# A change to a kernel

A Trainium2 kernel in raw Bass for eight cores. Each change is traced through the code before it is run; then its result is given, and at the end why.

## The inputs

From the reference program:

~~~python
D_MODEL = 2048
BATCH = 1
SEQ = 256
DEPTH = 1
CHUNK = 64
Q_BLOCK = 128
EPS = 1e-6
MLA_HEADS = 8
MLA_NOPE = 128
MLA_ROPE = 64
MLA_V = 128
MLA_Q_LORA = 512
MLA_KV_LORA = 512
ROPE_THETA = 10000.0
MLA_WIDTH = MLA_HEADS * MLA_V
POOL_WINDOWS = (2, 4, 8, 16)
POOL_GROUPS = 4
POOL_GROUP_W = 256
POOL_WIDTH = POOL_GROUPS * POOL_GROUP_W
GLA_HEADS = 4
GLA_DK = 128
GLA_DV = 256
GLA_GATE_RANK = 16
GLA_GATE_TAU = 16.0
GLA_QK_WIDTH = GLA_HEADS * GLA_DK
GLA_WIDTH = GLA_HEADS * GLA_DV
N_BRANCH = 3
BRANCH_WIDTH = 1024
SPLIT_SIZES = (MLA_Q_LORA, MLA_KV_LORA, MLA_ROPE, MLA_WIDTH,
               POOL_WIDTH, POOL_WIDTH,
               GLA_QK_WIDTH, GLA_QK_WIDTH, GLA_WIDTH,
               GLA_GATE_RANK, GLA_WIDTH,
               N_BRANCH * D_MODEL)
N_IN = sum(SPLIT_SIZES)
kernel_name = "hybrid_mla_pool_gla_gated_merge"
_drawn_inputs = setup_inputs
def setup_inputs(seed: int = 0) -> dict:
    key = jax.random.key(seed)
    ks = jax.random.split(key, 16)
    f32 = jnp.float32
    def nrm(k, shape, fan_in):
        return jax.random.normal(k, shape, f32) * (fan_in ** -0.5)
    def gain(k, shape):
        return 1.0 + 0.02 * jax.random.normal(k, shape, f32)
    return {
        "x": jax.random.normal(ks[0], (BATCH, SEQ, D_MODEL), f32),
        "positions": jnp.broadcast_to(jnp.arange(SEQ, dtype=jnp.int32)[None, :], (BATCH, SEQ)),
        "norm_g": gain(ks[1], (DEPTH, D_MODEL)),
        "w_in": nrm(ks[2], (DEPTH, D_MODEL, N_IN), D_MODEL),
        "b_merge": 0.02 * jax.random.normal(ks[3], (DEPTH, N_BRANCH, D_MODEL), f32),
        "mla_q_norm": gain(ks[4], (DEPTH, MLA_Q_LORA)),
        "mla_kv_norm": gain(ks[5], (DEPTH, MLA_KV_LORA)),
        "mla_w_uq": nrm(ks[6], (DEPTH, MLA_Q_LORA, MLA_HEADS * (MLA_NOPE + MLA_ROPE)), MLA_Q_LORA),
        "mla_w_ukv": nrm(ks[7], (DEPTH, MLA_KV_LORA, MLA_HEADS * (MLA_NOPE + MLA_V)), MLA_KV_LORA),
        "pool_w": nrm(ks[8], (DEPTH, POOL_GROUPS, POOL_GROUP_W, POOL_GROUP_W), POOL_GROUP_W),
        "pool_scale": gain(ks[9], (DEPTH, POOL_WIDTH)),
        "gla_w_gate": nrm(ks[10], (DEPTH, GLA_GATE_RANK, GLA_QK_WIDTH), GLA_GATE_RANK),
        "gla_b_gate": 0.02 * jax.random.normal(ks[11], (DEPTH, GLA_QK_WIDTH), f32),
        "gla_norm": gain(ks[12], (DEPTH, GLA_WIDTH)),
        "w_branch": nrm(ks[13], (DEPTH, N_BRANCH, BRANCH_WIDTH, D_MODEL), BRANCH_WIDTH),
        "w_out": nrm(ks[14], (DEPTH, D_MODEL, D_MODEL), D_MODEL),
        "final_norm": gain(ks[15], (D_MODEL,)),
    }
def setup_inputs(seed=0):
    import zlib
    import numpy as np
    out = dict(_drawn_inputs(seed))
    spreads = {}
    factors = {'norm_g': 3.685,
     'b_merge': 8.0,
     'mla_q_norm': 50.145,
     'mla_kv_norm': 48.646,
     'pool_scale': 95.559,
     'gla_b_gate': 41.222,
     'gla_norm': 200.0,
     'final_norm': 20.689}
    for name, (base, spread) in spreads.items():
        noise = np.random.default_rng([zlib.crc32(name.encode()), seed]).standard_normal(out[name].shape)
        drawn = base * np.exp(spread * noise) if base else spread * noise
        out[name] = __import__('jax').numpy.asarray(drawn.astype(out[name].dtype))
    for name, factor in factors.items():
        out[name] = (out[name] * factor).astype(out[name].dtype)
    return out
~~~

## The kernel

This version passes the check below. Parts that the changes do not touch are left out, as marked.

~~~python
from contextlib import ExitStack
import numpy as np
import concourse.bass as bass
from concourse import mybir
from concourse.alu_op_type import AluOpType as ALU
ACT = mybir.ActivationFunctionType
F32 = mybir.dt.float32
I32 = mybir.dt.int32
AX_X = mybir.AxisListType.X
CORES = 8
P = 128
D = 2048
SEQ = 256
TB = SEQ // P
OWN = SEQ // CORES
# ... lines 16 to 18 left out
HEADS, NOPE, ROPE, DV = 8, 128, 64, 128
HALF = ROPE // 2
QW = NOPE + ROPE
LORA = 512
G_HEADS, G_DK, G_DV, G_RANK, G_TAU = 4, 128, 256, 16, 16.0
WINDOWS = (2, 4, 8, 16)
GROUPS = 4
WIDTH = 1024
NEG = -1e30
KT = D // P
LT = LORA // P
NCOL = 512
SMALL = ROPE + G_RANK
C_Q, C_KV, C_KROPE, C_ZA = 0, LORA, 2 * LORA, 2 * LORA + ROPE
C_UB = C_ZA + WIDTH
C_ZB = C_UB + WIDTH
C_QC = C_ZB + WIDTH
C_VC = C_QC + 2 * LORA
C_LR = C_VC + WIDTH
C_ZC = C_LR + G_RANK
C_GATES = C_ZC + WIDTH
# ... lines 40 to 50 stand in the diff
def _all(name):
# ... lines 52 to 59 stand in the diff
    places, room_after, head = [], [], 0
    for s, size in enumerate(sizes):
        if head + size > RING:
# ... lines 63 to 69 left out
K_ID, K_FREQ, K_CAUSAL = 0, P, P + HALF
K_BAND = K_CAUSAL + TB * OWN
K_END = K_BAND + P
R_BIAS, R_FNORM, R_POOL, R_GLA = 0, 3 * NCOL, 4 * NCOL, 4 * NCOL + 256
R_END = R_GLA + 256
# ... lines 75 to 105 left out
    tok = token_order(core)
    return np.where(tok // CHUNK <= tok[-1] // CHUNK, 0.0, NEG).astype(np.float32)[None]
def trunk_kernel(nc, x, positions, consts, mask, rows, spread, gains, gate_w, small_w, w_in, mla_w_uq, mla_w_ukT, mla_w_uv,
# ... lines 109 to 116 stand in the diff
        "last": w_out[D - 2 * P:D, :].rearrange("(p t) n -> p t n", t=2),
    }
    for n in range(3):
        source[f"branch{n}"] = w_branch[n].rearrange("(k p t) n -> p k (t n)", p=P, t=2)
    with ExitStack() as ctx:
        def sb(name, shape, dt=F32):
            return ctx.enter_context(nc.sbuf_tensor(name, shape, dt))[tuple(slice(None) for _ in shape)]
        def sem(name):
            return ctx.enter_context(nc.semaphore(name))
        ring = sb("ring", [P, RING])
        x_tok = sb("x_tok", [P, TB, D])
        h_all = sb("h_all", [P, KT * SEQ])
        hT = h_all.rearrange("p (k t) -> p k t", k=KT)
        h_own = sb("h_own", [P, KT, OWN])
        mixT = sb("mixT", [P, KT * P])
        poolT = mixT.rearrange("p (k t) -> p k t", k=KT)
        k_dec = mixT[:, 0:G_HEADS * SEQ].rearrange("p (h t) -> p h t", h=G_HEADS)
        glaT = h_all[:, 0:KT * P].rearrange("p (k t) -> p k t", k=KT)
        merged, mergedT = (h_all[:, KT * P + n * NCOL:KT * P + (n + 1) * NCOL] for n in range(2))
        head_mem = sb("head_mem", [P, 4 * WIDTH])
        row_in, spread_in = head_mem[0:G4, 0:R_END], head_mem[0:G4, R_END:R_END + P]
        q_lat, q_latT, mix_latT, soft = (head_mem[:, n * WIDTH:(n + 1) * WIDTH] for n in range(4))
        gates = [head_mem[:, n * NCOL:(n + 1) * NCOL] for n in range(3)]
        q_lat = q_lat.rearrange("p (m c) -> p m c", m=2)
# ... lines 141 to 148 stand in the diff
        logit = sb("logit", [P, G_HEADS, SEQ])
        scan_mem = sb("scan_mem", [P, G_HEADS * SEQ])
        bcum = scan_mem.rearrange("p (h t) -> p h t", h=G_HEADS)
# ... lines 152 to 155 left out
        row_all = sb("row_all", [P, R_END])
        gain = sb("gain", [P, KT + 2 * LT + G_HEADS])
        w_gate = sb("w_gate", [G_RANK, G_HEADS * G_DK])
        pos = sb("pos", [P, 3], I32)
        pos_f = sb("pos_f", [P, 4])
        ones = sb("ones", [P, SEQ])
# ... lines 162 to 164 left out
        k_rope, q_rope = sb("k_rope", [P, 2, 2, HALF]), sb("q_rope", [P, 2, 2, HALF])
        krT, lrT = sb("krT", [ROPE, SEQ]), sb("lrT", [G_RANK, SEQ])
        cq_tok, cqT = sb("cq_tok", [P, P]), sb("cqT", [P, LT, OWN])
        q_tok = sb("q_tok", [P, 2, QW])
# ... lines 169 to 179 stand in the diff
        same_token = sb("same_token", [P, OWN])
        token_sum = sb("token_sum", [P, P])
        stat = sb("stat", [P, 48])
        ident, freq = const[:, K_ID:K_ID + P], const[:, K_FREQ:K_FREQ + HALF]
        causal = const[:, K_CAUSAL:K_BAND].rearrange("p (b i) -> p b i", b=TB)
        bandT = const[:, K_BAND:K_END]
        g_norm, g_q, g_kv, b_gate = gain[:, 0:KT], gain[:, KT:KT + LT], gain[:, KT + LT:KT + 2 * LT], gain[:, KT + 2 * LT:]
# ... lines 187 to 193 left out
        bank = [ctx.enter_context(nc.psum_tensor(f"bank{k}", [P, NCOL], F32))[:, :] for k in range(8)]
        slot_landed = [sem(f"slot_landed{k}") for k in range(LANDINGS)]
        x_landed = [sem(f"x_landed{k}") for k in range(TB)]
        slot_used, const_landed, rows_landed = (sem("slot_used"), sem("const_landed"), sem("rows_landed"))
        gains_landed, pos_landed, gate_w_landed = (sem("gains_landed"), sem("pos_landed"), sem("gate_w_landed"))
        mask_landed, stored, same_done = (sem("mask_landed"), sem("stored"), sem("same_done"))
        token_sum_done, pool_const, ones_set = (sem("token_sum_done"), sem("pool_const"), sem("ones_set"))
# ... lines 201 to 203 left out
        pool_mixed, poolT_done, za_done, zb_silu = (sem("pool_mixed"), sem("poolT_done"), sem("za_done"), sem("zb_silu"))
        zb_done, zc_silu, zc_done, angle_step = (sem("zb_done"), sem("zc_silu"), sem("zc_done"), sem("angle_step"))
        angle_done, trig_done, c_ssq, c_ms = (sem("angle_done"), sem("trig_done"), sem("c_ssq"), sem("c_ms"))
        c_rstd, c_done, kr_done, rope_part = (sem("c_rstd"), sem("c_done"), sem("kr_done"), sem("rope_part"))
        k_rope_done, kr_turned, krT_done, lrT_done = (sem("k_rope_done"), sem("kr_turned"), sem("krT_done"), sem("lrT_done"))
        ckv_turned, ckvT_done, q_ssq, q_summed = (sem("ckv_turned"), sem("ckvT_done"), sem("q_ssq"), sem("q_summed"))
        q_ms, q_rstd, cq_done, cq_turned = (sem("q_ms"), sem("q_rstd"), sem("cq_done"), sem("cq_turned"))
        cqT_done, q_done, q_rope_done, q_turned = (sem("cqT_done"), sem("q_done"), sem("q_rope_done"), sem("q_turned"))
        qT_done, logit_ready, logit_done, soft_arg = (sem("qT_done"), sem("logit_ready"), sem("logit_done"), sem("soft_arg"))
# ... lines 213 to 215 left out
        q_lat_turned, q_latT_low, q_latT_high = (sem("q_lat_turned"), sem("q_latT_low"), sem("q_latT_high"))
        lat_mixed, mix_latT_done, scores_ready = (sem("lat_mixed"), sem("mix_latT_done"), sem("scores_ready"))
        scores_done, peak_done, probs_done, inv_done = (sem("scores_done"), sem("peak_done"), sem("probs_done"), sem("inv_done"))
        probs_turned, probsT_done, ya_done = (sem("probs_turned"), sem("probsT_done"), sem("ya_done"))
        ya_turned, yaT_done, pooled_done = (sem("ya_turned"), sem("yaT_done"), sem("pooled_done"))
        pooled_turned, pooledT_done, yb_done = (sem("pooled_turned"), sem("pooledT_done"), sem("yb_done"))
        yb_turned, ybT_done, qc_done, k_dec_done = (sem("yb_turned"), sem("ybT_done"), sem("qc_done"), sem("k_dec_done"))
        qc_turned, q_dec_done, coef_ready, coef_done = (sem("qc_turned"), sem("q_dec_done"), sem("coef_ready"), sem("coef_done"))
        gla_mixed, glaT_done, o_ssq, o_ms, o_rstd = (sem("gla_mixed"), sem("glaT_done"), sem("o_ssq"), sem("o_ms"), sem("o_rstd"))
        yc_done, yc_turned, ycT_done, bias_added = (sem("yc_done"), sem("yc_turned"), sem("ycT_done"), sem("bias_added"))
# ... lines 226 to 245 stand in the diff
                    sp.wait_ge(slot_used, ROOM_AFTER[s])
                dst, src = ring[:, PLACE[s]:PLACE[s] + kts * cols], source[name]
                if name in PAIRED:
                    sp.dma_start(dst, src[:, k]).then_inc(slot_landed[s % LANDINGS], 16)
                else:
                    sp.dma_start(dst.rearrange("p (t n) -> p t n", t=kts), src[:, k * kts:(k + 1) * kts]).then_inc(slot_landed[s % LANDINGS], 16)
            sp.wait_ge(y_done, 1)
            sp.dma_start(out[:, 0:256], y_out[:, 0:256]).then_inc(stored, 16)
            sp.wait_ge(stored, 32)
        @block.tensor
        def _(pe):
            mm = nc.tensor.matmul
            def slot(name, k):
                n, kts, cols = SLOTS[name]
                s = AT[name, k]
                pe.wait_ge(slot_landed[s % LANDINGS], 16 * (s // LANDINGS + 1))
                return ring[:, PLACE[s]:PLACE[s] + kts * cols].rearrange("p (t n) -> p t n", t=kts)
# ... lines 263 to 293 left out
            def spread_rows(n):
                if n:
                    pe.wait_ge(rows_copied, n)
                mm(bank[7], spread_in, row_in[:, n * NCOL:(n + 1) * NCOL], start=True, stop=True).then_inc(rows_spread, 1)
# ... lines 298 to 321 stand in the diff
                    last = nc.tensor.transpose(dst[:, n * P:(n + 1) * P], src.rearrange("p (c t) -> p t c", t=2)[:, n], ident)
                last.then_inc(done, 1)
            def gates_and_zc(first_kt, end_kt):
# ... lines 325 to 344 stand in the diff
                for m in range(2):
                    for tb in range(TB):
                        last = nc.tensor.transpose(bank[n][:, (TB * m + tb) * P:(TB * m + tb + 1) * P],
                                                   c_tok[:, tb, (2 * n + m) * P:(2 * n + m + 1) * P], ident)
                last.then_inc(ckv_turned, 1)
# ... lines 350 to 356 stand in the diff
                last = mm(bank[0][0:ROPE, tb * P:(tb + 1) * P], k_rope[:, tb].rearrange("p s f -> p (s f)"), ident, start=True, stop=True)
# ... lines 358 to 399 stand in the diff
            pe.wait_ge(ones_set, 1)
            for m in range(2):
                part = slice(m * SEQ, (m + 1) * SEQ)
                for kt in range(LT):
                    for j in range(G4):
                        mm(bank[1][group(j), part], q_latT[:, m, kt, group(j)], ckvT[:, kt, :], start=kt == 0, stop=False)
                for j in range(G4):
                    mm(bank[1][group(j), part], qrT[:, m, group(j)], krT, start=False, stop=False)
# ... lines 408 to 421 stand in the diff
                    kt = 2 * n + m
                    for tb in range(TB):
# ... lines 424 to 430 stand in the diff
                for kt in range(LT):
                    for j in range(G4):
                        h = 2 * j + m
# ... lines 434 to 495 stand in the diff
                mm(bank[OUT_BANK][group(j), :], ident[rows_, rows_], x_tok[rows_, TB - 1, j * NCOL:(j + 1) * NCOL], start=True, stop=False)
            for n in range(4):
                last = nc.tensor.transpose(bank[2 + n // 2][:, n % 2 * P:(n % 2 + 1) * P],
                                           merged.rearrange("p (h c t) -> p h t c", h=2, t=2)[:, n // 2, n % 2], ident)
# ... lines 500 to 518 left out
        def used(name):
            return AT[name, SLOTS[name][0] - 1] + 1
        @block.scalar
        def _(act):
            fn = nc.scalar.activation
# ... lines 524 to 533 left out
            fn(h_all[:, D:2 * D], x_tok[:, 1, :], ACT.Square, accum_out=ssq_x[:, 1:2]).then_inc(x_ssq, 1)
            act.wait_ge(x_ssq, 2)
            act.wait_ge(gains_landed, 16)
            for a in range(0, KT // 2, 2):
                act.wait_ge(xT_ready, a + 1)
                for n in range(2):
                    kt = 2 * a + n
                    fn(hT[:, kt, :], bank[a % 3][:, n * SEQ:(n + 1) * SEQ], ACT.Copy, scale=g_norm[:, kt:kt + 1]).then_inc(hT_even, 1)
            for n in range(R_END // NCOL):
                act.wait_ge(rows_spread, n + 1)
# ... lines 544 to 553 stand in the diff
                fn(junk, bank[tb], ACT.Square, accum_out=ssq_c[:, tb:tb + 1]).then_inc(c_ssq, 1)
            act.wait_ge(c_ssq, 2)
# ... lines 556 to 586 stand in the diff
            fn(soft, soft, ACT.Ln, bias=1.0).then_inc(soft_log, 1)
            act.wait_ge(scanned, G_HEADS)
            act.wait_ge(b_end_done, 1)
            act.wait_ge(neg_b_done, 1)
            for h in range(G_HEADS):
# ... lines 592 to 599 stand in the diff
            fn(ycT.rearrange("p n t -> p (n t)"), bank[YC_BANK][:, 0:256], ACT.Copy).then_inc(ycT_done, 1)
            act.wait_ge(merged_turned, 1)
            fn(mergedT[:, 0:256], bank[2][:, 0:256], ACT.Copy, scale=0.5).then_inc(mergedT_done, 1)
            act.wait_ge(slot_used, used("last"))
            fn(junk, bank[OUT_BANK], ACT.Square, accum_out=ssq_f).then_inc(f_ssq, 1)
            act.wait_ge(f_gained, 1)
            act.wait_ge(f_rstd, 1)
            fn(y_out[:, 256:512], y_gained[:, 256:512], ACT.Copy, scale=rstd_f).then_inc(y_high_done, 1)
            act.wait_ge(y_high_done, 1)
            act.dma_start(out[:, 256:512], y_out[:, 256:512]).then_inc(stored, 16)
        @block.vector
# ... lines 611 to 616 stand in the diff
                v.tensor_scalar(rstd_diag[:, tb, :], ident, rstd_x[:, tb:tb + 1], None, ALU.mult).then_inc(diag_done, 1)
            v.tensor_scalar(band_norm, bandT, rstd_x[:, 1:2], None, ALU.mult).then_inc(band_done, 1)
            for tb in range(TB):
                v.tensor_scalar(causal_norm[:, tb, :], causal[:, tb, :], rstd_x[:, tb:tb + 1], None, ALU.mult).then_inc(causal_done, 1)
            dve.wait_ge(gains_landed, 16)
            for a in range(1, KT // 2, 2):
                dve.wait_ge(xT_ready, a + 1)
                for n in range(2):
                    kt = 2 * a + n
                    v.tensor_scalar(hT[:, kt, :], bank[a % 3][:, n * SEQ:(n + 1) * SEQ], g_norm[:, kt:kt + 1], None, ALU.mult).then_inc(hT_odd, 1)
# ... lines 627 to 632 left out
            def gained(dst, src, gains_):
                n = gains_.shape[1]
                return v.tensor_tensor(dst, src.rearrange("p (k t) -> p k t", k=n), gains_.unsqueeze(2).broadcast_to(list(dst.shape)), ALU.mult)
            for q in range(4):
                dve.wait_ge(pool_mixed, q + 1)
                gained(poolT[:, 4 * q:4 * q + 4, :], bank[3 + q], g_norm[:, 4 * q:4 * q + 4]).then_inc(poolT_done, 1)
            def rotate(src, cos, sin, dst, done, n):
                v.tensor_tensor(rope_a, src, cos, ALU.mult).then_inc(rope_part, 1)
                v.tensor_tensor(rope_b, src, sin, ALU.mult).then_inc(rope_part, 1)
# ... lines 642 to 650 stand in the diff
            rotate(kr_tok.rearrange("p b (s f) -> p b s f", s=2), key_trig[0], key_trig[1], k_rope, k_rope_done, 0)
            dve.wait_ge(c_rstd, 1)
            for tb in range(TB):
                v.tensor_scalar(c_tok[:, tb, :], bank[tb], rstd_c[:, tb:tb + 1], None, ALU.mult).then_inc(c_done, 1)
            dve.wait_ge(ckv_turned, 1)
            gained(ckvT[:, 0:2, :], bank[0], g_kv[:, 0:2]).then_inc(ckvT_done, 1)
            dve.wait_ge(ckv_turned, 2)
            gained(ckvT[:, 2:4, :], bank[1], g_kv[:, 2:4]).then_inc(ckvT_done, 1)
            dve.wait_ge(q_summed, 1)
            v.tensor_scalar(ms_q, bank[2][:, 256:257], 1.0 / LORA, EPS, ALU.mult, ALU.add).then_inc(q_ms, 1)
            dve.wait_ge(q_rstd, 1)
# ... lines 662 to 686 stand in the diff
            dve.wait_ge(slot_used, used("uv"))
            dve.wait_ge(inv_done, 1)
            dve.wait_ge(za_done, 1)
            for m in range(2):
# ... lines 691 to 702 stand in the diff
            dve.wait_ge(soft_log, 1)
            v.scalar_tensor_tensor(out=all_logits, in0=all_logits, scalar=0.0, in1=soft, op0=ALU.min, op1=ALU.subtract).then_inc(log_a_done, 1)
            dve.wait_ge(log_a_done, 1)
            dve.wait_ge(ones_set, 1)
            for h in range(G_HEADS):
                v.tensor_tensor_scan(bcum[:, h, :], ones, logit[:, h, :], 0.0, ALU.mult, ALU.add).then_inc(scanned, 1)
# ... lines 709 to 729 stand in the diff
                dve.wait_ge(slot_used, used(f"branch{n}"))
                dst = gates[n] if turn_no else merged
                v.scalar_tensor_tensor(out=dst, in0=gates[n], scalar=1.0, in1=bank[BRANCH_BANK[turn_no]], op0=ALU.add, op1=ALU.mult).then_inc(gated, 1)
# ... lines 733 to 735 left out
                else:
                    dve.wait_ge(gated, turn_no + 1)
                    v.tensor_tensor(merged, merged, gates[n], ALU.add).then_inc(merged_done, 1)
# ... lines 739 to 827 left out
def kernel(x, positions, norm_g, w_in, b_merge, mla_q_norm, mla_kv_norm, mla_w_uq, mla_w_ukv, pool_w, pool_scale,
# ... lines 829 to 837 left out
    small = np.concatenate([w_in[:, C_KROPE:C_KROPE + ROPE], w_in[:, C_LR:C_LR + G_RANK]], axis=1)
# ... lines 839 to 856 left out
    for core in range(CORES):
# ... lines 858 to 873 left out
~~~

## The check

Each version is built for the chip and then run in the instruction-level simulator with its race detector on. The run must end, and the outputs must be finite and agree with the reference within bounds. A version can fail by a data race, a semaphore race, a deadlock, NaN or inf, wrong values, a read of memory that it has not written, or a refusal by the build. The simulator fills memory that was never written with NaN and refuses most reads of bytes that still belong to an earlier tile.

## Change 1, to the kernel above

~~~diff
--- before.py
+++ after.py
@@ -40,11 +40,11 @@
 RING = 22528
 LANDINGS = 16
 PAIRED = ("branch0", "branch1", "branch2", "out")
-A_COLS = C_QC
-G_COLS = G_RANK + WIDTH + 3 * D
-A_KROPE, A_ZA, A_UB = C_KROPE, C_ZA, C_UB
-G_ZC, G_GATES = G_RANK, G_RANK + WIDTH
-SLOTS = {"a": (KT, 1, A_COLS), "g": (KT, 1, G_COLS), "qk": (8, 2, 2 * LORA), "vc": (8, 2, WIDTH), "uq": (4, 1, HEADS * QW),
+W_COLS = C_VC - C_ZA
+G_COLS = WIDTH + 3 * D
+W_UB, W_ZB, W_Q, W_K = C_UB - C_ZA, C_ZB - C_ZA, C_QC - C_ZA, C_QC + LORA - C_ZA
+G_GATES = WIDTH
+SLOTS = {"lat": (4, 4, 2 * LORA), "w": (KT, 1, W_COLS), "g": (KT, 1, G_COLS), "vc": (8, 2, WIDTH), "uq": (4, 1, HEADS * QW),
          "uk": (1, HEADS, LORA), "uv": (2, 2, WIDTH), "pool": (1, 2 * GROUPS, 256), "out": (7, 2, D), "last": (2, 1, D)}
 for _n in range(3):
     SLOTS[f"branch{_n}"] = (4, 2, D)
@@ -52,8 +52,8 @@
     return [(name, k) for k in range(SLOTS[name][0])]
 def _some(name, first, end):
     return [(name, k) for k in range(first, end)]
-STREAM = (_all("a") + _some("g", 0, 3) + _all("pool") + _all("uq") + _some("g", 3, 5) + _all("uk") + _some("g", 5, 10) + _all("uv")
-          + _some("g", 10, KT) + [s for name in ("qk", "branch1", "vc", "branch0", "branch2", "out", "last") for s in _all(name)])
+STREAM = (_all("lat") + _some("w", 0, 3) + _all("uq") + _some("w", 3, 5) + _all("uk") + _some("w", 5, KT) + _some("g", 0, 2) + _all("pool")
+          + _some("g", 2, 3) + _all("uv") + _some("g", 3, KT) + [s for name in ("vc", "branch1", "branch0", "branch2", "out", "last") for s in _all(name)])
 AT = {slot: n for n, slot in enumerate(STREAM)}
 def ring_places():
     sizes = [SLOTS[name][1] * SLOTS[name][2] for name, _ in STREAM]
@@ -109,8 +109,7 @@
                  pool_w, w_branch, w_out, out):
     w_in_d = w_in.rearrange("(t p) n -> p t n", p=P)
     source = {
-        "a": w_in_d[:, :, 0:A_COLS], "g": w_in_d[:, :, C_LR:C_LR + G_COLS],
-        "qk": w_in_d[:, :, C_QC:C_QC + 2 * LORA], "vc": w_in_d[:, :, C_VC:C_VC + WIDTH],
+        "lat": w_in_d[:, :, 0:2 * LORA], "w": w_in_d[:, :, C_ZA:C_VC], "g": w_in_d[:, :, C_ZC:C_ZC + G_COLS], "vc": w_in_d[:, :, C_VC:C_VC + WIDTH],
         "uq": mla_w_uq.rearrange("(t p) n -> p t n", p=P),
         "uk": mla_w_ukT, "uv": mla_w_uv.rearrange("(t p) n -> p t n", p=P),
         "pool": pool_w.rearrange("g (t p) n -> p (g t) n", p=P), "out": w_out.rearrange("(k p t) n -> p k (t n)", p=P, t=2),
@@ -141,8 +140,10 @@
         q_latT = q_latT.rearrange("p (m k q) -> p m k q", m=2, k=LT)
         mix_latT = mix_latT.rearrange("p (k q) -> p k q", k=LT)
         k_decay = soft.rearrange("p (h t) -> p h t", h=G_HEADS)
-        c_tok = sb("c_tok", [P, TB, LORA])
-        cT_mem = sb("cT_mem", [P, LT * SEQ])
+        lat_mem = sb("lat_mem", [P, TB * LORA + LT * SEQ])
+        small = lat_mem[:, 0:KT * SMALL].rearrange("p (k n) -> p k n", k=KT)
+        c_tok = lat_mem[:, 0:TB * LORA].rearrange("p (b c) -> p b c", b=TB)
+        cT_mem = lat_mem[:, TB * LORA:]
         ckvT = cT_mem.rearrange("p (k t) -> p k t", k=LT)
         probs = cT_mem[:, 0:2 * SEQ].rearrange("p (m t) -> p m t", m=2)
         probsT = cT_mem[:, 2 * SEQ:].rearrange("p (b m q) -> p b m q", b=TB, m=2)
@@ -169,11 +170,13 @@
         qnT, qrT = sb("qnT", [P, 2, P]), sb("qrT", [ROPE, 2, P])
         za, zb, zc = sb("za", [P, 256]), sb("zb", [P, 256]), sb("zc", [P, 256])
         pooled, pooledT = sb("pooled", [P, 256]), sb("pooledT", [P, 2, P])
+        lr_tok = pooled[:, 0:TB * G_RANK].rearrange("p (b r) -> p b r", b=TB)
         ya, yb, yc = sb("ya", [P, 256]), sb("yb", [P, 256]), sb("yc", [P, 256])
         yaT, ybT, ycT = sb("yaT", [P, 2, P]), sb("ybT", [P, 2, P]), sb("ycT", [P, 2, P])
         qc_tok, q_dec = sb("qc_tok", [P, P]), sb("q_dec", [P, G_HEADS, OWN])
         coefT = sb("coefT", [P, TB, P])
         y_out, y_gained = sb("y_out", [P, NCOL]), scan_mem[:, 0:NCOL]
+        zero_row = y_out[0:1, :]
         rstd_diag = sb("rstd_diag", [P, TB, P])
         band_norm, causal_norm = sb("band_norm", [P, P]), sb("causal_norm", [P, TB, OWN])
         mask_row = sb("mask_row", [1, SEQ])
@@ -226,20 +229,23 @@
         gate_done, gated, merged_done, merged_turned = (sem("gate_done"), sem("gated"), sem("merged_done"), sem("merged_turned"))
         mergedT_done, f_ssq, f_summed, f_gained = (sem("mergedT_done"), sem("f_ssq"), sem("f_summed"), sem("f_gained"))
         f_rstd, y_done, f_ms, y_high_done = (sem("f_rstd"), sem("y_done"), sem("f_ms"), sem("y_high_done"))
+        small_landed, lr_done, zero_set, k_copied = (sem("small_landed"), sem("lr_done"), sem("zero_set"), sem("k_copied"))
+        lr_turned = sem("lr_turned")
         def group(j):
             return slice(j * OWN, (j + 1) * OWN)
         MERGE_ORDER = (1, 0, 2)
         KR_BANKS = (3, 6)
-        LR_BANK, ZC_BANK, GATE_BANKS = 3, 4, (5, 6, 7)
-        K_BANKS, QC_BANK = (0, 3, 4, 5), 6
-        GLA_BANKS = (1, 2, 0, 3)
-        BRANCH_BANK = (7, 6, 1)
-        VC_BANK, YC_BANK, OUT_BANK = 4, 5, 5
+        K_BANKS, QC_BANK = (3, 6), 7
+        ZC_BANK, GATE_BANKS = 4, (5, 6, 7)
+        LINEAR_BANK = 3
+        VC_BANK, YC_BANK, OUT_BANK = 0, 4, 5
+        BRANCH_BANK = (1, 2, 3)
         block = ctx.enter_context(nc.Block())
         @block.sync
         def _(sp):
             for tb in range(TB):
                 sp.dma_start(x_tok[:, tb, :], x[tb * P:(tb + 1) * P, :]).then_inc(x_landed[tb], 16)
+            sp.dma_start(small, small_w).then_inc(small_landed, 16)
             for s, (name, k) in enumerate(STREAM):
                 n, kts, cols = SLOTS[name]
                 if ROOM_AFTER[s]:
@@ -298,24 +304,43 @@
             pe.wait_ge(own_copied, 1)
             pe.wait_ge(rows_landed, 32)
             pe.wait_ge(poolT_done, 4)
+            pe.wait_ge(small_landed, 16)
             for kt in range(KT):
                 first, end = kt == 0, kt == KT - 1
-                w = slot("a", kt)[:, 0]
-                w_z = w[:, A_ZA:].rearrange("p (s n) -> p s n", s=3)
+                if kt % 4 == 0:
+                    w_lat = slot("lat", kt // 4)
+                w = w_lat[:, kt % 4]
                 for tb in range(TB):
                     tokens = hT[:, kt, tb * P:(tb + 1) * P]
                     mm(bank[tb], tokens, w[:, LORA:2 * LORA], start=first, stop=end)
-                    mm(bank[KR_BANKS[tb]][:, 0:ROPE], tokens, w[:, A_KROPE:A_ZA], start=first, stop=end)
+                    mm(bank[KR_BANKS[tb]][:, 0:SMALL], tokens, small[:, kt, :], start=first, stop=end)
                 for j in range(G4):
-                    mm(bank[2][group(j), 0:P], h_own[:, kt, :], w[:, j * P:(j + 1) * P], start=first, stop=end)
+                    last = mm(bank[2][group(j), 0:P], h_own[:, kt, :], w[:, j * P:(j + 1) * P], start=first, stop=end)
+                if kt % 4 == 3:
+                    last.then_inc(slot_used, 1)
+                if kt < R_END // NCOL:
+                    spread_rows(kt)
+            def gates_and_pool(kt, w):
+                first, end = kt == 0, kt == KT - 1
+                w_z = w[:, 0:W_Q].rearrange("p (s n) -> p s n", s=3)
                 for j in range(G4):
                     mm(bank[4][group(j), :].rearrange("p (s n) -> p s n", s=2), h_own[:, kt, :], w_z[:, 0:3:2, j * 256:(j + 1) * 256],
                        start=first, stop=end)
                 for j in range(G4):
-                    last = mm(bank[5][group(j), 0:256], poolT[:, kt, group(j)], w_z[:, 1, j * 256:(j + 1) * 256], start=first, stop=end)
+                    mm(bank[5][group(j), 0:256], poolT[:, kt, group(j)], w_z[:, 1, j * 256:(j + 1) * 256], start=first, stop=end)
+            def linear_qk(kt, w):
+                first, end = kt == 0, kt == KT - 1
+                for h in range(G_HEADS):
+                    mm(bank[QC_BANK][group(h), 0:G_DK], h_own[:, kt, :], w[:, W_Q + h * G_DK:W_Q + (h + 1) * G_DK], start=first, stop=end)
+                for h in range(G_HEADS):
+                    last = mm(bank[K_BANKS[h // 2]][:, h % 2 * SEQ:(h % 2 + 1) * SEQ], w[:, W_K + h * G_DK:W_K + (h + 1) * G_DK], hT[:, kt, :],
+                              start=False, stop=end and h % 2 == 1)
                 last.then_inc(slot_used, 1)
-                if kt < R_END // NCOL:
-                    spread_rows(kt)
+            def wide(first_kt, end_kt):
+                for kt in range(first_kt, end_kt):
+                    w = slot("w", kt)[:, 0]
+                    gates_and_pool(kt, w)
+                    linear_qk(kt, w)
             def turn(dst, src, ready, at, done):
                 pe.wait_ge(ready, at)
                 for n in range(2):
@@ -325,20 +350,23 @@
                 for kt in range(first_kt, end_kt):
                     first, end = kt == 0, kt == KT - 1
                     w = slot("g", kt)[:, 0]
-                    mm(bank[LR_BANK][0:G_RANK, 0:SEQ], w[:, 0:G_RANK], hT[:, kt, :], start=first, stop=end)
                     for j in range(G4):
-                        mm(bank[ZC_BANK][group(j), 0:256], h_own[:, kt, :], w[:, G_ZC + j * 256:G_ZC + (j + 1) * 256], start=first, stop=end)
+                        mm(bank[ZC_BANK][group(j), 0:256], h_own[:, kt, :], w[:, j * 256:(j + 1) * 256], start=first, stop=end)
                     for n in range(3):
                         for j in range(G4):
                             at = G_GATES + n * D + j * NCOL
                             last = mm(bank[GATE_BANKS[n]][group(j), :], h_own[:, kt, :], w[:, at:at + NCOL], start=first, stop=end)
                     last.then_inc(slot_used, 1)
+            w = slot("w", 0)[:, 0]
+            gates_and_pool(0, w)
             pe.wait_ge(kr_done, TB)
-            pe.wait_ge(za_done, 1)
-            pe.wait_ge(zb_silu, 1)
-            pe.wait_ge(pooled_done, 1)
+            pe.wait_ge(lr_done, TB)
+            pe.wait_ge(ones_set, 1)
+            pe.wait_ge(zero_set, 1)
+            for k_bank in K_BANKS:
+                mm(bank[k_bank], ones[0:1, 0:P], zero_row, start=True, stop=False)
             pe.wait_ge(rows_copied, R_END // NCOL)
-            gates_and_zc(0, 1)
+            linear_qk(0, w)
             pe.wait_ge(const_landed, 16)
             pe.wait_ge(c_done, 2)
             for n in range(2):
@@ -350,7 +378,7 @@
             pe.wait_ge(q_ssq, 1)
             pe.wait_ge(token_sum_done, 1)
             mm(bank[2][:, 256:257], token_sum, ssq_q, start=True, stop=True).then_inc(q_summed, 1)
-            gates_and_zc(1, 2)
+            wide(1, 2)
             pe.wait_ge(ckvT_done, 2)
             pe.wait_ge(k_rope_done, 2)
             for tb in range(TB):
@@ -358,42 +386,35 @@
             last.then_inc(kr_turned, 1)
             pe.wait_ge(cq_done, 1)
             nc.tensor.transpose(bank[1][:, 0:P], cq_tok, ident).then_inc(cq_turned, 1)
-            for n in range(2):
-                last = nc.tensor.transpose(bank[2][:, n * P:(n + 1) * P], pooled[:, n * P:(n + 1) * P], ident)
-            last.then_inc(pooled_turned, 1)
-            gates_and_zc(2, 3)
-            pe.wait_ge(pooledT_done, 1)
-            w = slot("pool", 0)
-            for kt in range(2):
-                for g in range(GROUPS):
-                    last = mm(bank[2][group(g), 0:256], pooledT[:, kt, group(g)], w[:, 2 * g + kt, :], start=kt == 0, stop=kt == 1)
-            last.then_inc(slot_used, 1)
+            for tb in range(TB):
+                last = nc.tensor.transpose(bank[2][0:G_RANK, tb * P:(tb + 1) * P], lr_tok[:, tb, :], ident)
+            last.then_inc(lr_turned, 1)
+            wide(2, 3)
             pe.wait_ge(cqT_done, 1)
             pe.wait_ge(krT_done, 1)
             project("uq", bank[0], 2 * QW, lambda kt, j: cqT[:, kt, :])
-            gates_and_zc(3, 4)
+            wide(3, 4)
+            pe.wait_ge(lrT_done, 1)
             pe.wait_ge(q_rope_done, 2)
             for m in range(2):
                 nc.tensor.transpose(bank[1][:, m * P:(m + 1) * P], q_tok[:, m, 0:NOPE], ident)
             for m in range(2):
                 last = mm(bank[1][0:ROPE, (2 + m) * P:(3 + m) * P], q_rope[:, m].rearrange("p s f -> p (s f)"), ident, start=True, stop=True)
             last.then_inc(q_turned, 1)
-            turn(bank[2], yb, yb_done, 1, yb_turned)
-            gates_and_zc(4, 5)
+            wide(4, 5)
             pe.wait_ge(qT_done, 2)
             w = slot("uk", 0)
             for m in range(2):
                 for j in range(G4):
                     last = mm(bank[m][group(j), :], qnT[:, m, group(j)], w[:, 2 * j + m, :], start=True, stop=True)
             last.then_inc(slot_used, 1)
-            gates_and_zc(5, 6)
-            pe.wait_ge(ybT_done, 1)
+            wide(5, 6)
             for m in range(2):
                 pe.wait_ge((q_lat_low, q_lat_high)[m], 1)
                 for kt in range(LT):
                     last = nc.tensor.transpose(bank[(2, 0)[m]][:, kt * P:(kt + 1) * P], q_lat[:, m, kt * P:(kt + 1) * P], ident)
                 last.then_inc(q_lat_turned, 1)
-            gates_and_zc(6, 7)
+            wide(6, KT)
             pe.wait_ge(q_latT_low, 1)
             pe.wait_ge(q_latT_high, 1)
             pe.wait_ge(mask_landed, 16)
@@ -408,14 +429,28 @@
                 for j in range(G4):
                     last = mm(bank[1][group(j), part], ones[0:1, 0:OWN], mask_row, start=False, stop=True)
             last.then_inc(scores_ready, 1)
-            gates_and_zc(7, 8)
+            pe.wait_ge(za_done, 1)
+            pe.wait_ge(zb_silu, 1)
+            pe.wait_ge(pooled_done, 1)
+            pe.wait_ge(k_copied, 2)
+            pe.wait_ge(qc_done, 1)
+            gates_and_zc(0, 1)
+            for n in range(2):
+                last = nc.tensor.transpose(bank[LINEAR_BANK][:, n * P:(n + 1) * P], pooled[:, n * P:(n + 1) * P], ident)
+            last.then_inc(pooled_turned, 1)
             pe.wait_ge(probs_done, 2)
             for tb in range(TB):
                 for m in range(2):
                     n = TB * tb + m
                     last = nc.tensor.transpose(bank[2][:, n * P:(n + 1) * P], probs[:, m, tb * P:(tb + 1) * P], ident)
             last.then_inc(probs_turned, 1)
-            gates_and_zc(8, 9)
+            gates_and_zc(1, 2)
+            pe.wait_ge(pooledT_done, 1)
+            w = slot("pool", 0)
+            for kt in range(2):
+                for g in range(GROUPS):
+                    last = mm(bank[LINEAR_BANK][group(g), 0:256], pooledT[:, kt, group(g)], w[:, 2 * g + kt, :], start=kt == 0, stop=kt == 1)
+            last.then_inc(slot_used, 1)
             pe.wait_ge(probsT_done, 1)
             for n in range(2):
                 for m in range(2):
@@ -424,7 +459,8 @@
                         last = mm(bank[n][:, m * 2 * P:(m + 1) * 2 * P], c_tok[:, tb, kt * P:(kt + 1) * P],
                                   probsT[:, tb].rearrange("p m q -> p (m q)"), start=tb == 0, stop=tb == TB - 1)
                 last.then_inc(lat_mixed, 1)
-            gates_and_zc(9, 10)
+            gates_and_zc(2, 3)
+            turn(bank[LINEAR_BANK], yb, yb_done, 1, yb_turned)
             pe.wait_ge(mix_latT_done, 2)
             w = [slot("uv", k) for k in range(2)]
             for m in range(2):
@@ -434,62 +470,58 @@
                         last = mm(bank[2][group(j), m * DV:(m + 1) * DV], mix_latT[:, kt, m * P + j * OWN:m * P + (j + 1) * OWN],
                                   w[kt // 2][:, kt % 2, h * DV:(h + 1) * DV], start=kt == 0, stop=kt == LT - 1)
             last.then_inc(slot_used, 2)
-            gates_and_zc(10, 11)
+            gates_and_zc(3, 4)
             turn(bank[0], ya, ya_done, 2, ya_turned)
-            gates_and_zc(11, KT)
-            pe.wait_ge(lrT_done, 1)
+            pe.wait_ge(ybT_done, 1)
             pe.wait_ge(gate_w_landed, 16)
-            for h in range(G_HEADS):
-                mm(bank[1 + h // 2][:, h % 2 * SEQ:(h % 2 + 1) * SEQ], w_gate[:, h * G_DK:(h + 1) * G_DK], lrT,
+            def logits(h):
+                mm(bank[LINEAR_BANK][:, h % 2 * SEQ:(h % 2 + 1) * SEQ], w_gate[:, h * G_DK:(h + 1) * G_DK], lrT,
                    start=True, stop=True).then_inc(logit_ready, 1)
-            pe.wait_ge(yaT_done, 1)
-            pe.wait_ge(zc_silu, 1)
-            pe.wait_ge(bias_added, 3)
-            for k in range(SLOTS["qk"][0]):
-                w = slot("qk", k)
-                for t in range(2):
-                    kt = 2 * k + t
-                    for h in range(G_HEADS):
-                        mm(bank[QC_BANK][group(h), 0:G_DK], h_own[:, kt, :], w[:, t, h * G_DK:(h + 1) * G_DK], start=kt == 0, stop=kt == KT - 1)
-                for t in range(2):
-                    kt = 2 * k + t
-                    for h in range(G_HEADS):
-                        last = mm(bank[K_BANKS[h]][:, 0:SEQ], w[:, t, LORA + h * G_DK:LORA + (h + 1) * G_DK], hT[:, kt, :],
-                                  start=kt == 0, stop=kt == KT - 1)
-                last.then_inc(slot_used, 1)
-            pe.wait_ge(qc_done, 1)
-            nc.tensor.transpose(bank[QC_BANK][:, 0:P], qc_tok, ident).then_inc(qc_turned, 1)
+            logits(0)
+            logits(1)
+            gates_and_zc(4, 5)
+            pe.wait_ge(logit_done, 2)
+            logits(2)
+            logits(3)
+            gates_and_zc(5, 7)
+            pe.wait_ge(logit_done, G_HEADS)
+            nc.tensor.transpose(bank[LINEAR_BANK][:, 0:P], qc_tok, ident).then_inc(qc_turned, 1)
+            gates_and_zc(7, 8)
+            pe.wait_ge(q_dec_done, 1)
+            pe.wait_ge(k_dec_done, G_HEADS)
+            for tb in range(TB):
+                for h in range(G_HEADS):
+                    last = mm(bank[LINEAR_BANK][:, tb * P + h * OWN:tb * P + (h + 1) * OWN], k_dec[:, h, tb * P:(tb + 1) * P], q_dec[:, h, :],
+                              start=True, stop=True)
+            last.then_inc(coef_ready, 1)
+            gates_and_zc(8, 9)
+            pe.wait_ge(coef_done, 1)
+            for q in range(4):
+                if q:
+                    pe.wait_ge(glaT_done, q)
+                for n in range(4):
+                    kt = 4 * q + n
+                    for tb in range(TB):
+                        last = mm(bank[LINEAR_BANK][:, n * P:(n + 1) * P], x_tok[:, tb, kt * P:(kt + 1) * P], coefT[:, tb, :],
+                                  start=tb == 0, stop=tb == TB - 1)
+                last.then_inc(gla_mixed, 1)
+                gates_and_zc(9 + q, 10 + q)
+            gates_and_zc(13, KT)
             def branch(turn_no, yT, first_slot, end_slot):
                 name = f"branch{MERGE_ORDER[turn_no]}"
                 for k in range(first_slot, end_slot):
                     project_slot(name, k, bank[BRANCH_BANK[turn_no]], NCOL, lambda kt, j: yT[:, kt % 2, group(kt // 2)])
-            pe.wait_ge(ybT_done, 1)
-            branch(0, ybT, 0, 1)
-            pe.wait_ge(q_dec_done, 1)
-            pe.wait_ge(k_dec_done, G_HEADS)
-            for tb in range(TB):
-                for h in range(G_HEADS):
-                    last = mm(bank[QC_BANK][:, tb * P + h * OWN:tb * P + (h + 1) * OWN], k_dec[:, h, tb * P:(tb + 1) * P], q_dec[:, h, :],
-                              start=True, stop=True)
-            last.then_inc(coef_ready, 1)
-            branch(0, ybT, 1, 3)
-            pe.wait_ge(coef_done, 1)
-            pe.wait_ge(logit_done, G_HEADS)
-            for q in range(4):
-                for n in range(4):
-                    kt = 4 * q + n
-                    for tb in range(TB):
-                        last = mm(bank[GLA_BANKS[q]][:, n * P:(n + 1) * P], x_tok[:, tb, kt * P:(kt + 1) * P], coefT[:, tb, :],
-                                  start=tb == 0, stop=tb == TB - 1)
-                last.then_inc(gla_mixed, 1)
-            branch(0, ybT, 3, 4)
+            pe.wait_ge(yaT_done, 1)
             pe.wait_ge(glaT_done, 4)
             project("vc", bank[VC_BANK], 256, lambda kt, j: glaT[:, kt, group(j)])
+            branch(0, ybT, 0, 4)
+            pe.wait_ge(zc_silu, 1)
             branch(1, yaT, 0, 2)
             turn(bank[YC_BANK], yc, yc_done, 1, yc_turned)
             branch(1, yaT, 2, 4)
             pe.wait_ge(ycT_done, 1)
             branch(2, ycT, 0, 4)
+            pe.wait_ge(bias_added, 3)
             pe.wait_ge(merged_done, 3)
             for j in range(G4):
                 rows_ = slice(P - OWN, P)
@@ -544,10 +576,7 @@
                 fn(row_all[:, n * NCOL:(n + 1) * NCOL], bank[7], ACT.Copy).then_inc(rows_copied, 1)
             act.wait_ge(angle_done, 2)
             fn(trig.rearrange("p c n -> p (c n)"), trig.rearrange("p c n -> p (c n)"), ACT.Sin).then_inc(trig_done, 1)
-            act.wait_ge(slot_used, used("a"))
-            fn(za, bank[4][:, 0:256], ACT.Silu).then_inc(za_done, 1)
-            fn(zb, bank[4][:, 256:512], ACT.Silu).then_inc(zb_silu, 1)
-            fn(pooled, bank[5][:, 0:256], ACT.Copy).then_inc(pooled_done, 1)
+            act.wait_ge(slot_used, used("lat"))
             for tb in range(TB):
                 if tb:
                     act.wait_ge(c_ssq, tb)
@@ -556,31 +585,32 @@
             fn(junk[:, 0:P], bank[2][:, 0:P], ACT.Square, accum_out=ssq_q).then_inc(q_ssq, 1)
             act.wait_ge(kr_turned, 1)
             fn(krT, bank[0][0:ROPE, 0:SEQ], ACT.Copy).then_inc(krT_done, 1)
+            act.wait_ge(lr_turned, 1)
+            fn(lrT, bank[2][0:G_RANK, 0:SEQ], ACT.Copy).then_inc(lrT_done, 1)
             act.wait_ge(slot_used, used("uq"))
             fn(q_tok.rearrange("p m n -> p (m n)"), bank[0][:, 0:2 * QW], ACT.Copy).then_inc(q_done, 1)
             act.wait_ge(q_turned, 1)
             fn(qnT.rearrange("p m t -> p (m t)"), bank[1][:, 0:2 * P], ACT.Copy).then_inc(qT_done, 1)
             fn(qrT.rearrange("p m t -> p (m t)"), bank[1][0:ROPE, 2 * P:4 * P], ACT.Copy).then_inc(qT_done, 1)
-            act.wait_ge(yb_turned, 1)
-            fn(ybT.rearrange("p n t -> p (n t)"), bank[2][:, 0:256], ACT.Copy).then_inc(ybT_done, 1)
             act.wait_ge(slot_used, used("uk"))
             fn(q_lat[:, 0, :], bank[0], ACT.Copy).then_inc(q_lat_low, 1)
             act.wait_ge(q_lat_turned, 1)
             fn(q_latT[:, 0].rearrange("p k q -> p (k q)"), bank[2], ACT.Copy).then_inc(q_latT_low, 1)
+            act.wait_ge(slot_used, used("w"))
+            fn(za, bank[4][:, 0:256], ACT.Silu).then_inc(za_done, 1)
+            fn(zb, bank[4][:, 256:512], ACT.Silu).then_inc(zb_silu, 1)
+            fn(pooled, bank[5][:, 0:256], ACT.Copy).then_inc(pooled_done, 1)
+            fn(qc_tok, bank[QC_BANK][:, 0:G_DK], ACT.Copy).then_inc(qc_done, 1)
             act.wait_ge(peak_done, 1)
             scale = float(QW) ** -0.5
             for m in range(2):
                 fn(probs[:, m, :], bank[1][:, m * SEQ:(m + 1) * SEQ], ACT.Exp, bias=neg_peak[:, m:m + 1], scale=scale, accum_out=row_sum[:, m:m + 1]).then_inc(probs_done, 1)
             act.wait_ge(probs_turned, 1)
             fn(probsT.rearrange("p b m q -> p (b m q)"), bank[2], ACT.Copy).then_inc(probsT_done, 1)
+            act.wait_ge(yb_turned, 1)
+            fn(ybT.rearrange("p n t -> p (n t)"), bank[LINEAR_BANK][:, 0:256], ACT.Copy).then_inc(ybT_done, 1)
             act.wait_ge(ya_turned, 1)
             fn(yaT.rearrange("p n t -> p (n t)"), bank[0][:, 0:256], ACT.Copy).then_inc(yaT_done, 1)
-            act.wait_ge(slot_used, used("g"))
-            fn(lrT, bank[LR_BANK][0:G_RANK, 0:SEQ], ACT.Copy).then_inc(lrT_done, 1)
-            fn(zc, bank[ZC_BANK][:, 0:256], ACT.Silu).then_inc(zc_silu, 1)
-            for n in range(3):
-                act.wait_ge(bias_added, n + 1)
-                fn(gates[n], gates[n], ACT.Tanh, scale=0.5).then_inc(gate_done, 1)
             act.wait_ge(soft_arg, 1)
             fn(soft, soft, ACT.Exp).then_inc(soft_exp, 1)
             act.wait_ge(soft_exp, 1)
@@ -592,8 +622,11 @@
                 fn(k_decay[:, h, :], bcum[:, h, :], ACT.Exp, scale=-1.0 / G_TAU, bias=b_end[:, h:h + 1]).then_inc(k_decay_done, 1)
             for h in range(G_HEADS):
                 fn(q_dec[:, h, :], bcum[:, h, SEQ - OWN:SEQ], ACT.Exp, scale=1.0 / G_TAU, bias=neg_b_end[:, h:h + 1]).then_inc(q_decay_done, 1)
-            act.wait_ge(slot_used, used("qk"))
-            fn(qc_tok, bank[QC_BANK][:, 0:G_DK], ACT.Copy).then_inc(qc_done, 1)
+            act.wait_ge(slot_used, used("g"))
+            fn(zc, bank[ZC_BANK][:, 0:256], ACT.Silu).then_inc(zc_silu, 1)
+            for n in range(3):
+                act.wait_ge(bias_added, n + 1)
+                fn(gates[n], gates[n], ACT.Tanh, scale=0.5).then_inc(gate_done, 1)
             act.wait_ge(slot_used, used("vc"))
             fn(junk[:, 0:G_DV], bank[VC_BANK][:, 0:G_DV], ACT.Square, accum_out=ssq_o).then_inc(o_ssq, 1)
             act.wait_ge(yc_turned, 1)
@@ -611,6 +644,7 @@
         def _(dve):
             v = nc.vector
             v.memset(ones, 1.0).then_inc(ones_set, 1)
+            v.memset(zero_row, 0.0).then_inc(zero_set, 1)
             dve.wait_ge(const_landed, 16)
             dve.wait_ge(x_rstd, 1)
             for tb in range(TB):
@@ -642,9 +676,10 @@
                 dve.wait_ge(rope_part, 2 * n + 2)
                 v.tensor_tensor(dst[:, :, 0, :], rope_a[:, :, 0, :], rope_b[:, :, 1, :], ALU.subtract).then_inc(done, 1)
                 v.tensor_tensor(dst[:, :, 1, :], rope_a[:, :, 1, :], rope_b[:, :, 0, :], ALU.add).then_inc(done, 1)
-            dve.wait_ge(slot_used, used("a"))
+            dve.wait_ge(slot_used, used("lat"))
             for tb in range(TB):
                 v.tensor_copy(kr_tok[:, tb, :], bank[KR_BANKS[tb]][:, 0:ROPE]).then_inc(kr_done, 1)
+                v.tensor_copy(lr_tok[:, tb, :], bank[KR_BANKS[tb]][:, ROPE:SMALL]).then_inc(lr_done, 1)
             dve.wait_ge(kr_done, TB)
             dve.wait_ge(trig_done, 1)
             key_trig = [trig[:, c, 0:TB * HALF].rearrange("p (b f) -> p b f", b=TB).unsqueeze(2).broadcast_to([P, TB, 2, HALF]) for c in range(2)]
@@ -662,25 +697,28 @@
             v.tensor_scalar(cq_tok, bank[2][:, 0:P], rstd_q, None, ALU.mult).then_inc(cq_done, 1)
             dve.wait_ge(cq_turned, 1)
             gained(cqT, bank[1][:, 0:P], g_q).then_inc(cqT_done, 1)
-            dve.wait_ge(pooled_turned, 1)
-            v.tensor_copy(pooledT.rearrange("p n t -> p (n t)"), bank[2][:, 0:256]).then_inc(pooledT_done, 1)
             dve.wait_ge(q_done, 1)
             own_trig = [trig[:, c, TB * HALF:].unsqueeze(1).unsqueeze(1).broadcast_to([P, 2, 2, HALF]) for c in range(2)]
             dve.wait_ge(k_rope_done, 2)
             rotate(q_tok[:, :, NOPE:QW].rearrange("p m (s f) -> p m s f", s=2), own_trig[0], own_trig[1], q_rope, q_rope_done, 1)
-            dve.wait_ge(zb_done, 1)
-            dve.wait_ge(slot_used, used("pool"))
-            v.tensor_tensor(yb, bank[2][:, 0:256], zb, ALU.mult).then_inc(yb_done, 1)
             dve.wait_ge(slot_used, used("uk"))
             v.tensor_copy(q_lat[:, 1, :], bank[1]).then_inc(q_lat_high, 1)
             dve.wait_ge(q_lat_turned, 2)
             v.tensor_copy(q_latT[:, 1].rearrange("p k q -> p (k q)"), bank[0]).then_inc(q_latT_high, 1)
+            dve.wait_ge(slot_used, used("w"))
+            for n in range(2):
+                v.tensor_copy(k_dec[:, 2 * n:2 * n + 2, :], bank[K_BANKS[n]].rearrange("p (h t) -> p h t", h=2)).then_inc(k_copied, 1)
             dve.wait_ge(scores_ready, 1)
             v.tensor_reduce(peak, bank[1].rearrange("p (m t) -> p m t", m=2), AX_X, ALU.max).then_inc(scores_done, 1)
             dve.wait_ge(scores_done, 1)
             v.tensor_scalar(neg_peak, peak, -(float(QW) ** -0.5), None, ALU.mult).then_inc(peak_done, 1)
+            dve.wait_ge(pooled_turned, 1)
+            v.tensor_copy(pooledT.rearrange("p n t -> p (n t)"), bank[LINEAR_BANK][:, 0:256]).then_inc(pooledT_done, 1)
             dve.wait_ge(probs_done, 2)
             v.reciprocal(row_inv, row_sum).then_inc(inv_done, 1)
+            dve.wait_ge(zb_done, 1)
+            dve.wait_ge(slot_used, used("pool"))
+            v.tensor_tensor(yb, bank[LINEAR_BANK][:, 0:256], zb, ALU.mult).then_inc(yb_done, 1)
             for n in range(2):
                 dve.wait_ge(lat_mixed, n + 1)
                 gained(mix_latT[:, 2 * n:2 * n + 2, :], bank[n], g_kv[:, 2 * n:2 * n + 2]).then_inc(mix_latT_done, 1)
@@ -691,12 +729,9 @@
                 part = slice(m * DV, (m + 1) * DV)
                 v.scalar_tensor_tensor(out=ya[:, part], in0=bank[2][:, part], scalar=row_inv[:, m:m + 1], in1=za[:, part],
                                        op0=ALU.mult, op1=ALU.mult).then_inc(ya_done, 1)
-            dve.wait_ge(slot_used, used("g"))
-            for n in range(3):
-                v.tensor_tensor(gates[n], bank[GATE_BANKS[n]], row_all[:, R_BIAS + n * NCOL:R_BIAS + (n + 1) * NCOL], ALU.add).then_inc(bias_added, 1)
             for h in range(G_HEADS):
                 dve.wait_ge(logit_ready, h // 2 * 2 + 2)
-                v.tensor_scalar(logit[:, h, :], bank[1 + h // 2][:, h % 2 * SEQ:(h % 2 + 1) * SEQ], b_gate[:, h:h + 1], None, ALU.add).then_inc(logit_done, 1)
+                v.tensor_scalar(logit[:, h, :], bank[LINEAR_BANK][:, h % 2 * SEQ:(h % 2 + 1) * SEQ], b_gate[:, h:h + 1], None, ALU.add).then_inc(logit_done, 1)
             dve.wait_ge(logit_done, G_HEADS)
             all_logits = logit.rearrange("p h t -> p (h t)")
             v.scalar_tensor_tensor(out=soft, in0=all_logits, scalar=-1.0, in1=all_logits, op0=ALU.mult, op1=ALU.min).then_inc(soft_arg, 1)
@@ -709,21 +744,24 @@
             dve.wait_ge(scanned, G_HEADS)
             v.tensor_scalar(b_end, bcum[:, :, SEQ - OWN - 1], 1.0 / G_TAU, None, ALU.mult).then_inc(b_end_done, 1)
             v.tensor_scalar(neg_b_end, bcum[:, :, SEQ - OWN - 1], -1.0 / G_TAU, None, ALU.mult).then_inc(neg_b_done, 1)
-            dve.wait_ge(slot_used, used("qk"))
+            dve.wait_ge(k_copied, 2)
             dve.wait_ge(k_decay_done, G_HEADS)
             for h in range(G_HEADS):
-                v.tensor_tensor(k_dec[:, h, :], bank[K_BANKS[h]][:, 0:SEQ], k_decay[:, h, :], ALU.mult).then_inc(k_dec_done, 1)
+                v.tensor_tensor(k_dec[:, h, :], k_dec[:, h, :], k_decay[:, h, :], ALU.mult).then_inc(k_dec_done, 1)
             dve.wait_ge(qc_turned, 1)
             dve.wait_ge(q_decay_done, G_HEADS)
-            v.scalar_tensor_tensor(out=q_dec, in0=bank[QC_BANK][:, 0:P].rearrange("p (h t) -> p h t", h=G_HEADS), scalar=float(G_DK) ** -0.5,
+            v.scalar_tensor_tensor(out=q_dec, in0=bank[LINEAR_BANK][:, 0:P].rearrange("p (h t) -> p h t", h=G_HEADS), scalar=float(G_DK) ** -0.5,
                                    in1=q_dec, op0=ALU.mult, op1=ALU.mult).then_inc(q_dec_done, 1)
             dve.wait_ge(coef_ready, 1)
             dve.wait_ge(causal_done, TB)
-            v.tensor_tensor(coefT.rearrange("p b (h i) -> p b h i", h=G_HEADS), bank[QC_BANK][:, 0:TB * P].rearrange("p (b h i) -> p b h i", b=TB, h=G_HEADS),
+            v.tensor_tensor(coefT.rearrange("p b (h i) -> p b h i", h=G_HEADS), bank[LINEAR_BANK][:, 0:TB * P].rearrange("p (b h i) -> p b h i", b=TB, h=G_HEADS),
                             causal_norm.unsqueeze(2).broadcast_to([P, TB, G_HEADS, OWN]), ALU.mult).then_inc(coef_done, 1)
             for q in range(4):
                 dve.wait_ge(gla_mixed, q + 1)
-                gained(glaT[:, 4 * q:4 * q + 4, :], bank[GLA_BANKS[q]], g_norm[:, 4 * q:4 * q + 4]).then_inc(glaT_done, 1)
+                gained(glaT[:, 4 * q:4 * q + 4, :], bank[LINEAR_BANK], g_norm[:, 4 * q:4 * q + 4]).then_inc(glaT_done, 1)
+            dve.wait_ge(slot_used, used("g"))
+            for n in range(3):
+                v.tensor_tensor(gates[n], bank[GATE_BANKS[n]], row_all[:, R_BIAS + n * NCOL:R_BIAS + (n + 1) * NCOL], ALU.add).then_inc(bias_added, 1)
             def gate_branch(turn_no):
                 n = MERGE_ORDER[turn_no]
                 dve.wait_ge(gate_done, n + 1)
~~~

### Trace

1. Hunks in order.
 - Constants, STREAM, source: "a", "g", "qk" become "lat" (4 slots, 4×1024), "w" (16 slots) and a narrower "g"; "pool" and "vc" move.
 - Buffers: `lat_mem` replaces `c_tok` and `cT_mem` and also holds `small`; `lr_tok` sits in `pooled`; `zero_row` sits in `y_out`.
 - Semaphores and banks: five new semaphores; K in banks 3 and 6, qc in 7, `LINEAR_BANK` 3, vc 0, yc 4, branches 1, 2, 3.
 - SP: one new DMA into `small`.
 - PE: lat loop, `gates_and_pool`, `linear_qk`, `wide`, lr transposes, and a reordered linear branch.
 - ACT: za, zb, pooled and qc now follow `used("w")`; lrT is early; zc and gates are late.
 - DVE: `zero_row` memset, lr copies, K copies, in-place `k_dec`, later pooledT, yb and bias.

2. Columns. C_ZA=1088, C_UB=2112, C_ZB=3136, C_QC=4160, C_VC=5184, so W_COLS=4096, W_Q=3072 and W_K=3584. `w[:, 0:W_Q]` split by s=3 gives za, ub, zb, and `0:3:2` picks za and zb. "g" starts at C_ZC with 1024 zc columns, then 6144 gate columns, and G_GATES=1024 agrees. "lat" takes columns 0:1024; `w[:, LORA:2 * LORA]` is kv and `j * P` runs over the q latent. The indices hold.

3. Does PE use slots in STREAM order? Stream: lat 0-3, w0-2 at 4-6, uq 7-10, w3-4 at 11-12, uk 13, w5-15 at 14-24, g0-1 at 25-26, pool 27, g2 28, uv 29-30, g3-15 at 31-43, vc 44-51, branch1 52-55. PE: lat, `wide` through 2, uq, `wide(3,4)`, `wide(4,5)`, uk, `wide(5,6)`, `wide(6,KT)`, g0, g1, pool, g2, uv, g3 to g15, vc, `branch(0)`. The same order. Increments: lat at kt 3, 7, 11, 15; w once, in `linear_qk`; uv by 2. Thus used("lat")=4, used("w")=25, used("pool")=28, used("g")=44. All counts match.

4. Can landings s and s+16 share a semaphore in flight? The lightest 16-slot stretches still hold more than the 22528-column ring: slots 0-15 have nine 4096s, and 44-59 have 16384 plus eight 4096s. Slot s+16 therefore needs slot s freed first. Three g slots take 21504 columns, so no slot exceeds the ring.

5. `small` is columns 0:1280 of `lat_mem`, over `c_tok` (0:1024) and the first 256 of `cT_mem`. PE waits `small_landed` 16. `c_tok` writes follow `dve.wait_ge(slot_used, used("lat"))`, whose last increment follows the final small matmul; the Trainium skill's TensorE page says matmuls complete in order. `ckvT` is later still. The total size is unchanged, 2048 columns. The layout of `small_w` is in lines left out.

6. Are K's accumulation bits sound? Heads 0 and 1 share bank 3 across sixteen k-tiles, so two interleaved starts would clear each other's bits. Instead `mm(bank[k_bank], ones[0:1, 0:P], zero_row, start=True, stop=False)` writes zero over 128 partitions × 512 columns and sets every bit; all K matmuls then use start=False. At kt=0, 7 and 15 they add. The PSUM page calls last_mm without effect, so the missing stop on the even head changes no value. Operands are [1,128] and [1,512], both written, under `ones_set` and `zero_set`. Banks 3 and 6 held kr and lr; `kr_done` 2 and `lr_done` 2 are waited for. Bank 7 is free after `rows_copied` 5. QC starts at kt=0 in separate quadrants per head.

7. lr: `lr_tok` [128,16] per block comes from columns 64:80. The transposes write bank 2 after `cq_done`, itself after the ms_q read. ACT reads to lrT, and PE waits `lrT_done` before q_lat uses bank 2. ACT writes `pooled` only after `lr_turned`. No overlap.

8. Could `k_dec` overwrite a live `poolT` (both mixT)? The DVE copy waits used("w")=25, after w15's pool matmuls. K [128,512] goes into two heads of 256. The in-place multiply waits `k_copied` 2 and `k_decay_done` 4. Closed.

9. Entry to the g phase: banks 4, 5, 6, 7 were read by ACT (4, 5, 7) and DVE (3, 6). PE waits `za_done`, `zb_silu`, `pooled_done`, `k_copied` 2 and `qc_done`; ACT and DVE also work in different banks there.

10. Bank 3 by hand:
 - pooled transposes → DVE pooledT → pool matmul after `pooledT_done`.
 - DVE yb → turn after `yb_done` → ACT ybT → logits 0, 1 after `ybT_done`.
 - `logit_done` 2 → logits 2, 3; `logit_done` 4 → qc transpose.
 - `q_dec_done` → coef; `coef_done` → gla q=0; then q=1, 2, 3 each wait `glaT_done` q.
 - branch2 much later, after `glaT_done` 4.
 Each reader is waited for.

11. Bank 0: `mix_latT_done` 2 precedes the ya turn, and `yaT_done` precedes vc. Bank 1: probs read, then mix, then branch 0. Bank 2: `ya_done` 2 precedes `branch(1)`. Bank 4: `zc_silu` precedes `branch(1)` and the yc turn. Bank 5: `bias_added` 3 precedes the output matmul. The final transposes into 2 and 3 follow `merged_done` 3.

12. `glaT` is written over `h_all` 0:2048 during the g phase. `gates_and_zc` now reads only `h_own`; the lr matmul with hT is gone, so the last hT reader is w15. `gates` cover `head_mem` 0:1536, whose q_lat and q_latT readers ended at scores.

13. Cycles among PE, ACT and DVE? ACT between lrT and used("w") needs uq, q_turned, uk and the first q_lat_turned, all before `wide(6, KT)`. DVE likewise needs nothing from the moved za or zb before used("w"). Later ACT goes probsT, ybT, yaT, soft; PE supplies these before it waits for `q_dec_done`. DVE's bias wait for 44 follows glaT, and PE reaches g15 without needing the bias. No cycle here.

14. The Pool stream is left out. `c_rstd` and `q_rstd` are posted by neither printed ACT nor printed DVE lines, and `zb_done` likewise; zb_silu now arrives about twenty slots later. Were Pool to wait for zb_silu before posting c_rstd, PE would stick at `c_done`. The printed lines cannot settle that order. The aliasing of `junk` against `y_out` is also unseen.

15. Weighing. No printed line gives a race, a wrong sum or a cycle. The riskiest new access is the start=False K accumulation into reused banks 3 and 6, closed by `pe.wait_ge(lr_done, TB)` and the zero matmul. The remaining exposure is a deadlock through the unseen Pool order. The forecast is a pass.

Verdict before the run: it passes the check (chance of passing: 73 in 100).

### Result

The version passed the check.

## Why change 1 passed

A near version failed with a data race:

~~~text
PsumBankConflict: PSUM bank conflict (core 0): DVE READ(bank1) and the earlier PE WRITE(bank1) both use PSUM bank 1, partitions 0-31, and nothing orders them: the earlier instruction is PE instruction #229 and engine DVE is only synchronized with PE instructions through #227.
Prior Instruction I-464 :  PE Matmult out=[dt.float32@bank1_set+256:[[512, 16], [1, 128]]] in=[dt.float32@const_set:[[352, 128], [1, 128]], dt.float32@pooled_set+16:[[256, 128], [1, 16]]] start_tensor_calc=True stop_tensor_calc=True is_transpose=True tile_size=(128, 32) tile_position=(0, 0)  update:S[lr_turned]++1
[cut]
~~~

From that version to this one:

~~~diff
--- before.py
+++ after.py
@@ -388,5 +388,5 @@
             nc.tensor.transpose(bank[1][:, 0:P], cq_tok, ident).then_inc(cq_turned, 1)
             for tb in range(TB):
-                last = nc.tensor.transpose(bank[1][0:G_RANK, (1 + tb) * P:(2 + tb) * P], lr_tok[:, tb, :], ident)
+                last = nc.tensor.transpose(bank[2][0:G_RANK, tb * P:(tb + 1) * P], lr_tok[:, tb, :], ident)
             last.then_inc(lr_turned, 1)
             wide(2, 3)
@@ -587,5 +587,5 @@
             fn(krT, bank[0][0:ROPE, 0:SEQ], ACT.Copy).then_inc(krT_done, 1)
             act.wait_ge(lr_turned, 1)
-            fn(lrT, bank[1][0:G_RANK, P:3 * P], ACT.Copy).then_inc(lrT_done, 1)
+            fn(lrT, bank[2][0:G_RANK, 0:SEQ], ACT.Copy).then_inc(lrT_done, 1)
             act.wait_ge(slot_used, used("uq"))
             fn(q_tok.rearrange("p m n -> p (m n)"), bank[0][:, 0:2 * QW], ACT.Copy).then_inc(q_done, 1)
~~~

The fragile place is the pair of `lr_tok` transposes that PE issues straight after the transpose posting `cq_turned`. That increment releases DVE's `gained(cqT, bank[1][:, 0:P], g_q)`, so nothing holds PE off bank 1 while DVE reads it.

The near version wrote the transposes to `bank[1][0:G_RANK, (1 + tb) * P:(2 + tb) * P]`. Its columns were disjoint from DVE's, but the bank and partitions 0-31 were the same. The message names PE #229, the one updating `lr_turned`, and says DVE is synchronized only through #227. Two `lr_tok` transposes are issued and the second is #229, so #227 is the `cq_tok` transpose. The DVE read is cut from the message, but the one that `cq_turned` releases is the `cqT` read of bank 1.

Here the destination is `bank[2][0:G_RANK, tb * P:(tb + 1) * P]`. Bank 2's last DVE read is the one that makes `cq_tok`, and PE has passed `pe.wait_ge(cq_done, 1)`. ACT's earlier square read was covered by `q_ssq`. ACT copies `lrT` after `lr_turned`, and `pe.wait_ge(lrT_done, 1)` stands before PE's next bank 2 write, the first `q_lat` transposes.

The deciding rule is the PSUM page's, and the message agrees: two engines must be ordered per bank and 32-partition quadrant, whatever the columns. That page reports such pairs raising an error on trn2; neither version was run on a chip.

The trace in hindsight. The forecast was right. Step 7 decided it: it followed bank 2 from `cq_done` through `lr_turned` to `lrT_done`, though it never remarked that bank 1 was being read by DVE at that moment.

Step 4 is false in "slots 0-15 have nine 4096s": there are twelve (four lat, five w before uk, uk, two w after it), plus four of 1536, 55296 columns in all. Its conclusion stands, since that exceeds 22528.

Step 14's "about twenty slots later" holds only when measured from the latent squares, which now follow slot count 4. Counted along the stream, `zb_silu` moved from after 16 slots to after 25, which is nine. Step 14 rested on left-out lines: the Pool order and the place of `junk`. The pass settles both for the simulator: the run ended, and no race with `zero_row` was reported. Step 5 left the layout of `small_w` open; the matching outputs settle it.

To carry over. When a PE write is added right after an increment that releases another engine's PSUM read, compare bank and 32-partition quadrant rather than columns. Then find the wait covering that bank's last reader and the one before its next writer.
